# A change to a kernel

A Trainium2 kernel in raw Bass. Each change is traced through the code before it is run; then its result is given, and at the end why.

## The inputs

From the reference program:

~~~python
D_MODEL = 1024
BATCH = 1
SEQ = 256
DEPTH = 2
N_MIXERS = 2
N_A = (DEPTH + 1) // N_MIXERS
N_B = DEPTH // N_MIXERS
S5_WIDTH = D_MODEL
S5_GROUP = 16
S5_GROUPS = S5_WIDTH // S5_GROUP
S5_STATE = 64
S5_CHUNK = 128
S5_DT_MIN = 1e-3
S5_DT_MAX = 1e-1
N_HEADS = 8
HEAD_DIM = D_MODEL // N_HEADS
ATTN_WIDTH = N_HEADS * HEAD_DIM
MOBA_BLOCK = 256
MOBA_TOPK = 3
Q_BLOCK = 128
ROPE_THETA = 500000.0
ROT_DIM = HEAD_DIM // 4
D_FF = 2816
MACARON_WEIGHT = 0.5
EPS = 1e-6
GRID_W = 64
HEAD_DIM_2 = 64
ROPE_THETA_2 = 10000.0
NEG_INF = -1e30
A_HEADS = 8
A_KV_HEADS = 2
B_HEADS = 8
B_BRANCHES = ((128, 1), (512, 4), (2048, 16))
NUM_BUCKETS = 32
REL_MAX_DISTANCE = 1024
C_HEADS = 16
C_Q_RANK = 256
C_KV_RANK = 128
C_NOPE_DIM = 64
C_ROPE_DIM = 32
C_V_DIM = 64
D_FF_2 = 4 * D_MODEL
A_Q_W = A_HEADS * HEAD_DIM_2
A_KV_W = A_KV_HEADS * HEAD_DIM_2
B_W = B_HEADS * HEAD_DIM_2
AB_IN_W = A_Q_W + 2 * A_KV_W + 3 * B_W
AB_OUT_IN = A_Q_W + B_W
C_QK_DIM = C_NOPE_DIM + C_ROPE_DIM
def setup_inputs(seed=0):
    out = dict(first_inputs(seed))
    for name, value in second_inputs(seed + 1).items():
        if name != "x":
            out[name + "_2"] = value
    return out
def setup_inputs(seed=0):
    import zlib
    import numpy as np
    out = dict(_drawn_inputs(seed))
    spreads = {}
    factors = {'ffn_norm': 3.06,
     'mix_norm': 4.856,
     's5_a_re': 8.0,
     'moba_q_norm': 8.0,
     'moba_k_norm': 8.0,
     'norm_mix_g_2': 7.587,
     'norm_mlp_g_2': 2.716,
     'a_q_norm_g_2': 8.0,
     'a_k_norm_g_2': 8.0,
     'rel_bias_2': 3.854,
     'c_q_norm_g_2': 8.0,
     'c_kv_norm_g_2': 8.0,
     'final_norm_g_2': 2.713}
    for name, (base, spread) in spreads.items():
        noise = np.random.default_rng([zlib.crc32(name.encode()), seed]).standard_normal(out[name].shape)
        drawn = base * np.exp(spread * noise) if base else spread * noise
        out[name] = __import__('jax').numpy.asarray(drawn.astype(out[name].dtype))
    for name, factor in factors.items():
        out[name] = (out[name] * factor).astype(out[name].dtype)
    return out
~~~

## The kernel

This version passes the check below. Parts that the changes do not touch are left out, as marked.

~~~python
from contextlib import ExitStack
import numpy as np
import concourse.bass as bass
from concourse import mybir
ALU = mybir.AluOpType
ACT = mybir.ActivationFunctionType
AX = mybir.AxisListType
F32 = mybir.dt.float32
F32R = mybir.dt.float32r
BF16 = mybir.dt.bfloat16
P = 128
T = 256
TT = T // P
D = 1024
KT = D // P
CH = 2048
EPS = 1e-6
NSLOT = 3
NROW = 3
FFN_IT = 2816 // (2 * P)
MLP_IT = 4096 // (2 * P)
BODY = 6
NP_S5 = 32
# ... lines 24 to 30 stand in the diff
FIRST = {}
N_CHUNKS = 0
for _name, _n in STAGES:
    FIRST[_name] = N_CHUNKS
# ... lines 35 to 47 left out
C_ID = C_A + 3 * NP_S5
# ... lines 49 to 55 left out
def build(nc, wstream, xT, params, tgain, s5b, s5c, causal, onehot, logn, relb, out, scratch,
# ... lines 57 to 59 left out
    def S(name):
        if name not in sems:
            sems[name] = ctx.enter_context(nc.semaphore(name))
        return sems[name]
# ... lines 64 to 72 left out
    with ctx:
# ... lines 74 to 120 left out
        yhi = sb("yhi", [P, KT, T], F32R)
        ylo = sb("ylo", [P, KT, T], F32R)
# ... lines 123 to 126 left out
        vtok = sb("vtok", [P, TT, D])
# ... lines 128 to 134 left out
        nmx = sb("nmx", [P, 4, TT])
        rs = sb("rs", [P, 4, TT])
        rinv = sb("rinv", [P, 4, TT])
        moving_at()
        lg_at = at[0]
        lg = [sb(f"lg{b}", [P, TT, T]) for b in range(2)]
        pm = [sb(f"pm{b}", [P, TT, T]) for b in range(2)]
        pT = [sb(f"pT{b}", [P, TT, T]) for b in range(2)]
        assert at[0] <= nc.sbuf_usable_end, at[0]
        pm4 = pm + [sb(f"pm{2 + b}", [P, TT, T], where=tk_at + 2048 * b) for b in range(2)]
# ... lines 145 to 150 left out
        mask = sb("mask", [P, TT, T], where=qT_at + 8192)
        biasA = sb("biasA", [P, 5, 384], where=qT_at + 8192)
        biasB = sb("biasB", [P, 3, 384], where=kT_at + 8192)
# ... lines 154 to 157 left out
        ps = ctx.enter_context(nc.psum_tensor("ps", [P, 8, 512], F32))
        block = ctx.enter_context(nc.Block())
        ident = par[:, C_ID:C_ID + P]
# ... lines 161 to 167 left out
        whi_b = [whi[:, s, :].rearrange("p (k m) -> p k m", k=KT) for s in range(NSLOT)]
        wlo_b = [wlo[:, s, :].rearrange("p (k m) -> p k m", k=KT) for s in range(NSLOT)]
# ... lines 170 to 175 left out
        def bank2(b):
            return ps[:, b, :].rearrange("p (m t) -> p m t", m=2)
        def both(v):
            return v.unsqueeze(1).to_broadcast([P, 2, T])
        def half_bank(b, m):
            return ps[:, b, m * T:(m + 1) * T]
# ... lines 182 to 187 left out
        def turn(e, j):
            return e[:, 4 * j:4 * j + 4, :].unsqueeze(1).to_broadcast([P, 2, 4, NC])
        def four(b):
            return ps[:, b, :].rearrange("p (i r c) -> p i r c", i=2, r=4)
        GLU_BANKS, OUT_BANKS = (6, 7, 0, 1), (4, 5, 2, 3)
        def row(dst, W=256, norm=None, rope=None, v=None, dup=False, rev=False):
# ... lines 194 to 201 left out
        TOK = {
# ... lines 203 to 209 left out
        for st, rows in TOK.items():
# ... lines 211 to 215 left out
        HEADS = {
            "moba": [dict(q=qT[:, i, :], k=kT[:, i, :], v=128 * i, tile=i, row=0, dv=128, scale=128 ** -0.5,
                          bias="mask") for i in range(8)],
            "ab": [dict(q=qT[64 * (i % 2):64 * (i % 2) + 64, i // 2, :], k=kT[64 * (i % 2):64 * (i % 2) + 64, i // 4, :],
                        v=64 * (i // 4), tile=i // 2, row=64 * (i % 2), dv=64, scale=64 ** -0.5, bias=None)
                   for i in range(8)]
            + [dict(q=qT[64 * (i % 2):64 * (i % 2) + 64, 4 + i // 2, :],
                    k=kT[64 * (i % 2):64 * (i % 2) + 64, 2 + i // 2, :],
                    v=128 + 64 * i, tile=4 + i // 2, row=64 * (i % 2), dv=64, scale=64 ** -0.5, bias=i) for i in range(8)],
# ... lines 225 to 231 stand in the diff
        def odd_on_vector(hs, p):
            return all(hd["bias"] is None for hd in hs[2 * p:2 * p + 6])
        def n_keys(hd, t):
            return (t + 1) * P if hd["bias"] == "mask" else T
# ... lines 236 to 266 left out
        def _(sp):
            def load(n, i, slot):
                if i is not None or n >= NSLOT:
                    sp.wait_ge(S("wlo_ready"), at_iter(n - NSLOT + 1, NSLOT, i))
                src = wstream[n] if i is None else wstream[bass.ds(i * NSLOT + n, 1)].rearrange("o p c -> (o p) c")
# ... lines 272 to 357 left out
        def _(pool):
            n_chain = [0]
            def chain(ins):
                n_chain[0] += 1
                ins.then_inc(S("pool_chain"), 1)
                pool.wait_ge(S("pool_chain"), n_chain[0])
# ... lines 364 to 375 left out
            def token_rows(st):
                rows = [c for c in TOK[st] if c["dst"]]
# ... lines 378 to 403 left out
                for n, c in enumerate(rows):
# ... lines 405 to 407 left out
                    if n + 1 < len(rows) and c["norm"] and rows[n + 1]["norm"]:
                        roots(rows[n + 1])
                    if c["rope"]:
# ... lines 411 to 420 stand in the diff
                for p in range(KT):
                    b = slice(2 * (p % 2), 2 * (p % 2) + 2)
                    pool.wait_ge(S(st + "_exp"), 4 * p + 4)
                    chain(pool.tensor_tensor(rinv[:, b, :], rs[:, b, :],
                                             power[:, 1:2].unsqueeze(2).to_broadcast([P, 2, TT]), ALU.pow))
                    for s in (2 * p, 2 * p + 1):
                        x = pm4[s % 4]
                        pool.tensor_tensor(x[:, :, :], x[:, :, :],
                                           rinv[:, s % 4, :].unsqueeze(2).to_broadcast([P, TT, T]), ALU.mult)\
                            .then_inc(S(st + "_pn"), 1)
# ... lines 431 to 446 left out
            while m < NC:
                w = min(m, NC - 1 - m)
                rows = min(NP_S5, 512 // max(w, 1))
# ... lines 450 to 487 left out
            def add_turned(j):
# ... lines 489 to 492 left out
                pool.tensor_tensor(a[:, 0], a[:, 0], o[:, 1], ALU.add).then_inc(S("s5_a"), 1)
                pool.tensor_tensor(a[:, 1], a[:, 1], o[:, 0], ALU.subtract).then_inc(S("s5_a"), 1)
            def states(j):
                a, o = p1[j % 2], p2[j % 2]
                pool.wait_ge(S("s5_p"), j + 1)
                pool.tensor_tensor(a[:, 0], a[:, 0], o[:, 1], ALU.subtract).then_inc(S("s5_h"), 1)
                pool.tensor_tensor(a[:, 1], a[:, 1], o[:, 0], ALU.add).then_inc(S("s5_h"), 1)
            def load_k():
                pool.wait_ge(S("s5_kstored"), 64)
                pool.wait_ge(S("s5_kcleared"), 1)
                for g in range(2):
                    for l in range(NPH):
                        row = 64 * g + 16 * l
# ... lines 506 to 514 left out
            norm_scale(2)
            norm_scale(3)
            pool.dma_start(tg[:, :], tgain).then_inc(S("tg_loaded"), 16)
            pool.dma_start(mask[:, :, :], causal).then_inc(S("mask_loaded"), 16)
            norm_scale(4)
            token_rows("moba")
            for b in range(2):
                chain(pool.memset(pm[b][:, 0, P:T], 0.0))
            normalise("moba")
            norm_scale(5)
            pool.dma_start(rb[:, :], relb).then_inc(S("rb_loaded"), 16)
            pool.dma_start(oh[:, :], onehot).then_inc(S("rb_loaded"), 16)
            pool.dma_start(lgn[:, :], logn).then_inc(S("rb_loaded"), 16)
            norm_scale(6)
            pool.wait_ge(S("bvec_ready"), 1)
# ... lines 530 to 532 left out
            for hd in range(8):
                dst = biasA[:, hd, :] if hd < 5 else biasB[:, hd - 5, :]
                src = bass.AP(scratch.tensor, hd * 512, [[1, P], [1, 384]])
                pool.dma_start(dst, src).then_inc(S("bias_loaded"), 16)
# ... lines 537 to 541 left out
            pool.tensor_copy(kT[64:96, 1:16, :], kT[64:96, 0:1, :].to_broadcast([32, 15, T])).then_inc(S("mla_krs"), 1)
# ... lines 543 to 545 left out
        def _(pe):
            def mm(o, l, r, first, last):
                return pe.matmul(o, l, r, start=first, stop=last, skip_group_check=True)
            def mm3(o, lhi, llo, rhi, rlo, first, last):
                mm(o, lhi, rhi, first, False)
                mm(o, lhi, rlo, False, False)
                return mm(o, llo, rhi, False, last)
            def chunk_ready(n, i):
                pe.wait_ge(S("wlo_ready"), at_iter(n + 1, BODY, i))
            def settle(bank, c=0):
                mm(ps[0:32, bank, c:c + 64], zrow[0:1, 0:32], zrow[0:1, 0:64], True, True)
            def proj(n, i, bank, operand=None, wait_k=None, first_k=0, stop_k=None, after_fp32=False,
                     between=False):
                ohi, olo = operand or (xhi, xlo)
                slot = n % NSLOT
                chunk_ready(n, i)
                if after_fp32:
                    settle(bank)
                for m in range(2 if stop_k is None else 1):
                    if between and m == 1:
                        settle(bank, T)
                    for k in range(first_k if m == 0 else 0, stop_k or KT):
                        if m == 0 and wait_k:
                            pe.wait_ge(*wait_k(k))
                        w = slice(m * P, (m + 1) * P)
                        last = mm3(half_bank(bank, m), whi_b[slot][:, k, w], wlo_b[slot][:, k, w],
                                   ohi[:, k, :], olo[:, k, :], k == 0, k == KT - 1)
                if stop_k is None:
                    last.then_inc(S("w_used"), 1)
            def proj_first(n, bank, wait_k, operand=None):
                ohi, olo = operand or (xhi, xlo)
                slot = n % NSLOT
# ... lines 578 to 670 left out
            def s5():
# ... lines 672 to 715 left out
                def read_out(j):
# ... lines 717 to 722 left out
                    for r in range(4):
# ... lines 724 to 727 left out
                        for ri in range(2):
                            for g in range(2):
                                rows = slice(64 * g, 64 * g + 64)
# ... lines 731 to 734 left out
                def glu_part(q, ks):
                    n, bank = F + 4 + q, GLU_BANKS[q]
                    slot = n % NSLOT
# ... lines 738 to 774 left out
            def transposes(st, c):
                n = c["n_dst"]
                b, bank = n % NROW, 2 + n % 2
                pe.wait_ge(*tk_ready(st, c))
                if n >= 2:
                    pe.wait_ge(S(st + "_rowT"), n - 1)
                src = tsq[b] if c["dup"] else tk[b]
# ... lines 782 to 789 left out
            def project_rows(st):
                F, k = FIRST[st], NORM_OF[st]
                rows = TOK[st]
                waiting = []
                for c in rows:
# ... lines 795 to 800 stand in the diff
                        start_stage(k)
                        stats(k, tok=True)
                        if st == "ab":
                            dilated_rows()
                    if len(waiting) == NROW or (waiting and not c["dst"]):
                        transposes(st, waiting.pop(0))
                    if c["dst"]:
# ... lines 808 to 819 stand in the diff
                        pe.wait_ge(S(st + "_ptc"), s - 1)
                    for kt in range(TT):
                        for t in range(TT):
# ... lines 823 to 886 stand in the diff
                        pe.wait_ge(S(st + ("_ptc_even", "_ptc_odd")[s % 2]), s // 2)
                    for kt in range(TT):
                        for t in range(TT):
                            last = pe.transpose(ps[:, 2 + s % 2, kt * T + t * P:kt * T + (t + 1) * P],
                                                pm4[s % 4][:, t, kt * P:(kt + 1) * P], ident)
                    last.then_inc(S(st + "_pt"), 1)
                def pv(p):
                    pe.wait_ge(S(st + "_ptc_even"), p + 1)
                    pe.wait_ge(S(st + "_ptc_odd"), p + 1)
                    if p >= 2:
                        pe.wait_ge(S(st + "_olo"), p - 1)
                    for kt in range(TT):
                        for s in (2 * p, 2 * p + 1):
                            hd = hs[s]
                            last = pe.matmul(ps[hd["row"]:hd["row"] + 64, 4 + p % 2, 0:T],
# ... lines 902 to 915 stand in the diff
                    pe.wait_ge(S("mla_vc"), 4)
                    pe.wait_ge(S("mla_krs"), 1)
                else:
# ... lines 919 to 943 stand in the diff
                pe.wait_ge(S("rb_loaded"), 48)
                pe.matmul(ps[0:8, 1, :], rb[:, :], oh[:, :], start=True, stop=True).then_inc(S("bvec_sum"), 1)
            def mla_up():
                F = FIRST["mla"] + 2
                def up(u):
                    n = F + u // 2
                    slot = n % NSLOT
# ... lines 951 to 983 left out
                def keys():
                    chunk_ready(F + 2, None)
                    slot = (F + 2) % NSLOT
# ... lines 987 to 992 left out
                def values(tt):
                    slot = (F + 2) % NSLOT
                    pe.wait_ge(S("mla_qtok"), 2 * (2 + tt) + 2)
                    t = slice(tt * P, (tt + 1) * P)
                    for half in range(2):
# ... lines 998 to 1000 left out
                        last.then_inc(S("mla_v") if (tt, half) != (1, 1) else S("w_used"), 1)
# ... lines 1002 to 1016 left out
            ffn("ffn0")
            s5()
# ... lines 1019 to 1025 stand in the diff
            mlp("mlp0")
            project_rows("mla")
            mla_up()
            attention_pairs("mla", (0, 1, 6, 7))
# ... lines 1030 to 1037 left out
        def _(act):
            def split_hi(n, i=None):
                slot = n % NSLOT
                act.wait_ge(S(f"raw_landed{slot}"), at_iter(16 * (n // NSLOT + 1), 16 * BODY // NSLOT, i))
                if i is not None or n >= NSLOT:
                    act.wait_ge(S("w_used"), at_iter(n - NSLOT + 1, BODY, i))
                act.copy(whi[:, slot, :], raw[:, slot, :]).then_inc(S("whi_ready"), 1)
# ... lines 1045 to 1060 left out
            def out_projection(st, F):
                for q in range(3):
                    split_hi(F + q + 2)
                x_high(NORM_OF[st] + 1, before_last=lambda: split_hi(F + 5))
# ... lines 1065 to 1082 left out
            def spread():
# ... lines 1084 to 1086 left out
                for r in range(2):
                    for g in range(2):
                        rows = slice(64 * g, 64 * g + 64)
# ... lines 1090 to 1136 left out
            def s5():
# ... lines 1138 to 1168 left out
                for q in range(4):
                    if q in (1, 2):
                        split_hi(F + 4 + q + 2)
                    act.wait_ge(S("w_used"), F + 4 + q + 1)
                    if q:
                        act.wait_ge(S("s5_us"), q)
                    act.activation(gs[:, :, :], bank2(GLU_BANKS[q]), ACT.Sigmoid).then_inc(S("s5_sig"), 1)
                    if q == 2:
                        split_hi(F + 9)
# ... lines 1178 to 1183 stand in the diff
                def evacuate(c):
                    q, bank = c["q"], 4 + c["q"] % 3
                    act.wait_ge(S("w_used"), F + q + 1)
                    if q == 0:
                        act.wait_ge(S("rtok_ready"), ("moba", "ab", "mla").index(st) + 1)
# ... lines 1189 to 1204 left out
                    if c["v"]:
# ... lines 1206 to 1209 left out
                        last.then_inc(S(st + "_evac"), 1)
                def turned(c):
                    n = c["n_dst"]
                    bank = 2 + n % 2
                    kind, i0 = c["dst"]
                    act.wait_ge(S(st + "_rowt"), n + 1)
                    if kind in "qk":
                        dst, src = (qT if kind == "q" else kT)[:, i0:i0 + 2, :], bank2(bank)
                        if c["rev"]:
                            dst, src = dst.rearrange("p m (t c) -> p (m t) c", t=TT), reversed_tiles(src)
                        if kind == "q":
                            turned_row = act.activation(dst, src, ACT.Copy, scale=HEADS[st][0]["scale"])
                        else:
                            turned_row = act.copy(dst, src)
                        turned_row.then_inc(S(st + "_rowT"), 1)
                    elif kind == "cq":
                        act.copy(cqhi[:, :, :], bank2(bank)).then_inc(S("mla_cqhi"), 1)
                    else:
                        act.copy(ckhi[:, :], half_bank(bank, 0)).then_inc(S("mla_ckhi"), 1)
                        act.copy(kT[64:96, 0, :], half_bank(bank, 1)[64:96]).then_inc(S("mla_kr"), 1)
                for q, c in enumerate(TOK[st]):
                    split_hi(F + q + 2)
                    if q == 0:
# ... lines 1233 to 1238 stand in the diff
                    if c["dst"]:
                        waiting.append(c)
                if st == "mla":
# ... lines 1242 to 1288 stand in the diff
                        act.wait_ge(S(st + "_pv"), s // 2 - 1)
                    dst = pT4[s % 4][:, :, :]
                    if hs[s]["bias"] is None:
                        turned_copy = act.copy(dst, bank2(2 + s % 2))
                    else:
                        turned_copy = act.copy(dst.rearrange("p m (t c) -> p (m t) c", t=TT), reversed_tiles(bank2(2 + s % 2)))
                    turned_copy.then_inc(S(st + ("_ptc_even", "_ptc_odd")[s % 2]), 1)
# ... lines 1296 to 1313 stand in the diff
                out_projection(st, F + len(TOK[st]) + (3 if st == "mla" else 0))
            def mla_up():
                F = FIRST["mla"] + 2
                def queries(u):
                    for tt in range(TT):
                        if tt == 1 and u % 2 == 1:
                            act.wait_ge(S("w_used"), F + u // 2 + 1)
# ... lines 1321 to 1327 left out
                def turned_unit(u):
                    for m in range(2):
                        act.wait_ge(S("mla_qt"), 2 * u + m + 1)
                        act.activation(qT[0:96, 4 * u + 2 * m:4 * u + 2 * m + 2, :], bank2(4 + 2 * (u % 2) + m)[0:96],
                                       ACT.Copy, scale=HEADS["mla"][0]["scale"]).then_inc(S("mla_qTc"), 1)
                queries(0)
                queries(1)
                for b in range(4):
                    act.wait_ge(S("mla_kn"), b + 1)
                    for hf in range(2):
                        act.copy(kT[0:64, 4 * b + hf:4 * b + hf + 3:2, :], bank2(4 + b)[64 * hf:64 * hf + 64])\
                            .then_inc(S("mla_knc"), 1)
# ... lines 1340 to 1370 left out
            act.activation(Q["dt"], log_dt, ACT.Exp).then_inc(S("s5_exponentials"), 1)
            split_hi(2)
            act.wait_ge(S("s5_arguments"), 1)
            act.activation(Q["mag"], Q["x"], ACT.Exp).then_inc(S("s5_exponentials"), 1)
# ... lines 1375 to 1377 left out
            split_hi(3)
            ffn("ffn0")
            s5()
# ... lines 1381 to 1387 stand in the diff
            mlp("mlp0")
            project_rows("mla")
            mla_up()
            attention_pairs("mla")
# ... lines 1392 to 1408 left out
        def _(dve):
            n_chain = [0]
            def chain(ins):
                n_chain[0] += 1
                ins.then_inc(S("dve_chain"), 1)
                dve.wait_ge(S("dve_chain"), n_chain[0])
            def split_lo(n, i=None):
                slot = n % NSLOT
# ... lines 1417 to 1423 left out
            def advance(k, scale, banks, landed, before=lambda b: None, phased=False):
                for b in range(4):
# ... lines 1426 to 1428 left out
                    if phased:
                        for m in range(2):
                            hm = h[:, 2 * b + m, :].rearrange("p (t i) -> p t i", i=NPH)
                            add = dve.tensor_tensor(hm, half_bank(banks[b], m).rearrange("p (i t) -> p t i", i=NPH), hm,
# ... lines 1433 to 1534 left out
            def out_projection(st, F, banks, phased=False):
                advance(NORM_OF[st] + 1, 1.0, banks, lambda b: (S("w_used"), F + b + 1),
                        before=lambda b: split_lo(F + b + 2), phased=phased)
# ... lines 1538 to 1579 left out
            def s5():
# ... lines 1581 to 1651 left out
                for q in range(4):
# ... lines 1653 to 1658 left out
                    dve.tensor_tensor(us[:, :, :], sq[:, t, :], gs[:, :, :], ALU.mult).then_inc(S("s5_us"), 1)
                    dve.wait_ge(S("s5_yhi"), q + 1)
# ... lines 1661 to 1669 stand in the diff
                        dve.wait_ge(S("rb_loaded"), 48)
                        dve.tensor_tensor(bvec[:, :], ps[0:8, 1, :], lgn[:, :], ALU.add).then_inc(S("bvec_ready"), 1)
# ... lines 1672 to 1683 left out
                    for t in range(TT):
                        for hd in range(hn):
# ... lines 1686 to 1738 stand in the diff
                        dve.wait_ge(S(st + "_pv"), s // 2 - 1)
                    dve.tensor_copy(pT4[s % 4][:, :, :], bank2(3)).then_inc(S(st + "_ptc_odd"), 1)
                def out_low(p):
# ... lines 1742 to 1753 stand in the diff
                        out_low(p - 1)
                    if st == "mla" and p == 3:
                        split_lo(F + len(TOK[st]) + 4)
                out_low(KT - 1)
                out_projection(st, F + len(TOK[st]) + (3 if st == "mla" else 0), o_banks)
            def mla_up():
# ... lines 1760 to 1763 left out
                dve.tensor_tensor(cklo[:, :], half_bank(3, 0), ckhi[:, :], ALU.subtract).then_inc(S("mla_cklo"), 1)
# ... lines 1765 to 1772 left out
                for m in range(4):
                    if m < 3:
                        dve.wait_ge(S("mla_v"), m + 1)
                    else:
                        dve.wait_ge(S("w_used"), F + 3)
                    dve.tensor_copy(vtok[:, m // 2, 512 * (m % 2):512 * (m % 2) + 512], ps[:, m, :])\
                        .then_inc(S("mla_vc"), 1)
# ... lines 1780 to 1798 left out
            ffn("ffn0")
            s5()
# ... lines 1801 to 1807 stand in the diff
            mlp("mlp0")
            project_rows("mla")
            mla_up()
            attention_pairs("mla", (0, 1, 6, 7))
# ... lines 1812 to 1849 left out
def kernel(**inputs):
# ... lines 1851 to 1860 left out
    turned = np.arange(D).reshape(KT, 4, 2, 16).transpose(0, 2, 3, 1).reshape(D)
# ... lines 1862 to 1908 left out
    scratch = nc.dram_tensor("bias_rows", (8, 512), F32, kind="Internal").ap()
# ... lines 1910 to 1915 left out
~~~

## The check

Each version is built for the chip and then run in the instruction-level simulator with its race detector on. The run must end, and the outputs must be finite and agree with the reference within bounds. A version can fail by a data race, a semaphore race, a deadlock, NaN or inf, wrong values, a read of memory that it has not written, or a refusal by the build. The simulator fills memory that was never written with NaN and refuses most reads of bytes that still belong to an earlier tile. The race detector takes semaphore waits and drains, with what follows from them, as order. Queue order serves between TensorE's matmuls and transposes, except in the row-tile case below; on another engine it does not order a compute instruction's write after an earlier compute instruction's read, whatever the distance. It also counts as data races, when nothing orders them, two engines on one PSUM bank and 32-partition quadrant, reads included; two matmuls from different row tiles of one tiling mode into one bank and quadrant; and two Pool instructions in which different Q7 cores both read or both write the same 16 partitions, the cores being counted from each operand's start partition. A wait on an engine's compute instruction covers its earlier compute instructions. Most reads of SBUF or PSUM bytes last written under another tensor's name are refused, padding included.

## Change 1, to the kernel above

~~~diff
--- before.py
+++ after.py
@@ -24,7 +24,7 @@
 NPH = 4
 NC = T // NPH
 NEG = -1e30
-AB_ORDER = (0, 3, 1, 4, 2, 5, 6, 7, 8)
+AB_ORDER = (0, 3, 2, 4, 1, 5, 6, 7, 8)
 PI = 3.1415925
 STAGES = [("ffn0", 3 * FFN_IT), ("s5", 12), ("ffn1", 3 * FFN_IT), ("ffn2", 3 * FFN_IT), ("moba", 16),
           ("ffn3", 3 * FFN_IT), ("ab", 13), ("mlp0", 2 * MLP_IT), ("mla", 9), ("mlp1", 2 * MLP_IT)]
@@ -225,7 +225,8 @@
             "mla": [dict(q=qT[0:96, i, :], k=kT[0:96, i, :], v=64 * i, tile=i // 2, row=64 * (i % 2), dv=64,
                          scale=96 ** -0.5, bias=None) for i in range(16)],
         }
-        SCORE_BANKS = (0, 1, 6, 7)
+        SCORE_BANKS = (0, 1, 7, 6)
+        AHEAD = {"moba": 3, "ab": 2}
         for hs in HEADS.values():
             for n, hd in enumerate(hs):
                 hd["n_bias"] = sum(x["bias"] is not None for x in hs[:n])
@@ -411,10 +412,10 @@
                         turn_pairs(c)
             def normalise(st):
                 for s in range(len(HEADS[st])):
-                    b = s % 2
+                    b = s % 4
                     pool.wait_ge(S(st + "_exp"), 2 * s + 2)
                     chain(pool.tensor_tensor(rinv[:, b, :], rs[:, b, :], power[:, 1:2].to_broadcast([P, TT]), ALU.pow))
-                    pool.tensor_tensor(pm[b][:, :, :], pm[b][:, :, :],
+                    pool.tensor_tensor(pm4[b][:, :, :], pm4[b][:, :, :],
                                        rinv[:, b, :].unsqueeze(2).to_broadcast([P, TT, T]), ALU.mult)\
                         .then_inc(S(st + "_pn"), 1)
             def normalise_pairs(st):
@@ -795,6 +796,8 @@
                     q = c["q"]
                     if q >= 3:
                         pe.wait_ge(*evacuated(st, rows[q - 3]))
+                    if q == len(rows) - 1 and st in AHEAD:
+                        scores_ahead(st)
                     proj_tok(F + q, 4 + q % 3, c["W"] + (c["v"][1] if c["v"] and c["dst"] else 0),
                              wait_k=x_wait(k) if q == 0 else None)
                     if q == 0:
@@ -808,12 +811,40 @@
                         waiting.append(c)
                 for c in waiting[:1] if st == "mla" else waiting:
                     transposes(st, c)
-            def attention(st, o_banks):
+            def scores(st, heads):
+                hs = HEADS[st]
+                for s in heads:
+                    if s >= 4:
+                        pe.wait_ge(S(st + "_exp"), 2 * (s - 3))
+                for t in range(TT):
+                    for s in heads:
+                        w = n_keys(hs[s], t)
+                        last = pe.matmul(ps[:, SCORE_BANKS[s % 4], t * T:t * T + w],
+                                         hs[s]["q"][:, t * P:(t + 1) * P], hs[s]["k"][:, 0:w],
+                                         start=True, stop=True, skip_group_check=True)
+                        if t == TT - 1:
+                            last.then_inc(S(st + "_sc"), 1)
+            def out_part(st, FO, bank, m, k0, k1):
+                slot = FO % NSLOT
+                w = slice(m * P, (m + 1) * P)
+                for k in range(k0, k1):
+                    pe.wait_ge(S(st + "_olo"), k + 1)
+                    last = mm3(half_bank(bank, m), whi_b[slot][:, k, w], wlo_b[slot][:, k, w],
+                               yhi[:, k, :], ylo[:, k, :], k == 0 and m == 0, k == KT - 1)
+                return last
+            def scores_ahead(st):
+                if st == "ab":
+                    pe.wait_ge(S("bvec_ready"), 1)
+                pe.wait_ge(S(st + "_rowT"), 6 if st == "moba" else 3)
+                if st == "moba":
+                    for s in range(3):
+                        scores(st, (s,))
+                else:
+                    scores(st, (0, 1))
+            def attention_heads(st, o_banks):
                 F, hs = FIRST[st], HEADS[st]
                 n = len(hs)
-                FO = F + len(TOK[st]) + (3 if st == "mla" else 0)
-                def head_ready(k):
-                    return S(st + "_olo"), k + 1
+                FO = F + len(TOK[st])
                 def turn(s):
                     pe.wait_ge(S(st + "_pn"), s + 1)
                     if s >= 2:
@@ -823,64 +854,45 @@
                             if n_keys(hs[s], t) <= kt * P:
                                 continue
                             last = pe.transpose(ps[:, 2 + s % 2, kt * T + t * P:kt * T + (t + 1) * P],
-                                                pm[s % 2][:, t, kt * P:(kt + 1) * P], ident)
+                                                pm4[s % 4][:, t, kt * P:(kt + 1) * P], ident)
                     last.then_inc(S(st + "_pt"), 1)
                 def pv(s):
                     hd = hs[s]
                     pe.wait_ge(S(st + "_ptc"), s + 1)
-                    if hd["tile"] >= 2:
-                        pe.wait_ge(S(st + "_olo"), hd["tile"] - 1)
+                    if s >= 2:
+                        pe.wait_ge(S(st + "_olo"), s - 1)
                     for kt in range(TT):
-                        q0 = kt * P if hd["bias"] == "mask" else 0
-                        o = ps[hd["row"]:hd["row"] + hd["dv"], 4 + hd["tile"] % 2, q0:T]
-                        last = pe.matmul(o, vtok[:, kt, hd["v"]:hd["v"] + hd["dv"]], pT[s % 2][:, kt, q0:T],
-                                         start=kt == 0, stop=kt == TT - 1, skip_group_check=True)
+                        last = pe.matmul(ps[:, 4 + s % 2, kt * P:T], vtok[:, kt, hd["v"]:hd["v"] + P],
+                                         pT[s % 2][:, kt, kt * P:T], start=kt == 0, stop=kt == TT - 1,
+                                         skip_group_check=True)
                     last.then_inc(S(st + "_pv"), 1)
-                def scores(s):
-                    hd = hs[s]
-                    if s >= 2:
-                        pe.wait_ge(S(st + "_exp"), 2 * (s - 1))
-                    for t in range(TT):
-                        w = n_keys(hd, t)
-                        last = pe.matmul(ps[:, s % 2, t * T:t * T + w], hd["q"][:, t * P:(t + 1) * P], hd["k"][:, 0:w],
-                                         start=True, stop=True, skip_group_check=True)
-                    last.then_inc(S(st + "_sc"), 1)
-                if st == "mla":
-                    pe.wait_ge(S("mla_qTc"), 8)
-                    pe.wait_ge(S("mla_knc"), 8)
-                    pe.wait_ge(S("mla_vc"), 4)
-                    pe.wait_ge(S("mla_krs"), 1)
-                else:
-                    pe.wait_ge(S(st + "_rowT"), sum(c["dst"] is not None for c in TOK[st]))
-                    pe.wait_ge(S(st + "_evac"), sum(c["v"] is not None for c in TOK[st]))
-                    if st == "ab":
-                        pe.wait_ge(S("bvec_ready"), 1)
-                for s in range(n + 3):
-                    if s < n:
-                        scores(s)
-                    if 0 <= s - 2 < n:
-                        turn(s - 2)
-                    if 0 <= s - 3 < n:
-                        pv(s - 3)
-                    if s >= n and s < n + 2:
-                        k0, k1 = ((0, 4), (4, 6))[s - n]
-                        proj(FO, None, o_banks[0], operand=(yhi, ylo), wait_k=head_ready, first_k=k0, stop_k=k1)
-                for q in range(4):
-                    proj(FO + q, None, o_banks[q], operand=(yhi, ylo), wait_k=head_ready if q == 0 else None,
-                         first_k=6 if q == 0 else 0)
+                if st not in AHEAD:
+                    pe.wait_ge(S(st + "_rowT"), KT)
+                    for s in range(3):
+                        scores(st, (s,))
+                pe.wait_ge(S(st + "_rowT"), KT)
+                pe.wait_ge(S(st + "_evac"), sum(c["v"] is not None for c in TOK[st]))
+                for s in range(n):
+                    turn(s)
+                    if s >= 1:
+                        pv(s - 1)
+                    if s + 3 < n:
+                        scores(st, (s + 3,))
+                    if s == n - 2:
+                        chunk_ready(FO, None)
+                        out_part(st, FO, o_banks[0], 0, 0, 4)
+                    if s == n - 1:
+                        out_part(st, FO, o_banks[0], 1, 0, 4)
+                pv(n - 1)
+                out_part(st, FO, o_banks[0], 0, 4, 7)
+                out_part(st, FO, o_banks[0], 1, 4, 7)
+                out_part(st, FO, o_banks[0], 0, 7, 8)
+                out_part(st, FO, o_banks[0], 1, 7, 8).then_inc(S("w_used"), 1)
+                for q in range(1, 4):
+                    proj(FO + q, None, o_banks[q], operand=(yhi, ylo))
             def attention_pairs(st, o_banks):
                 F, hs = FIRST[st], HEADS[st]
                 FO = F + len(TOK[st]) + (3 if st == "mla" else 0)
-                def scores(p):
-                    if p >= 2:
-                        pe.wait_ge(S(st + "_exp"), 4 * (p - 1))
-                    for t in range(TT):
-                        for s in (2 * p, 2 * p + 1):
-                            last = pe.matmul(ps[:, SCORE_BANKS[s % 4], t * T:(t + 1) * T],
-                                             hs[s]["q"][:, t * P:(t + 1) * P], hs[s]["k"][:, 0:T],
-                                             start=True, stop=True, skip_group_check=True)
-                            if t == TT - 1:
-                                last.then_inc(S(st + "_sc"), 1)
                 def turn(s):
                     pe.wait_ge(S(st + "_pn"), s + 1)
                     if s >= 2:
@@ -902,14 +914,6 @@
                                              vtok[:, kt, hd["v"]:hd["v"] + 64], pT4[s % 4][:, kt, :],
                                              start=kt == 0, stop=kt == TT - 1, skip_group_check=True)
                     last.then_inc(S(st + "_pv"), 1)
-                def out_part(m, k0, k1):
-                    slot = FO % NSLOT
-                    w = slice(m * P, (m + 1) * P)
-                    for k in range(k0, k1):
-                        pe.wait_ge(S(st + "_olo"), k + 1)
-                        last = mm3(half_bank(o_banks[0], m), whi_b[slot][:, k, w], wlo_b[slot][:, k, w],
-                                   yhi[:, k, :], ylo[:, k, :], k == 0 and m == 0, k == KT - 1)
-                    return last
                 if st == "mla":
                     pe.wait_ge(S("mla_qTc"), 8)
                     pe.wait_ge(S("mla_knc"), 8)
@@ -919,25 +923,26 @@
                     pe.wait_ge(S(st + "_rowT"), sum(c["dst"] is not None for c in TOK[st]))
                     pe.wait_ge(S(st + "_evac"), sum(c["v"] is not None for c in TOK[st]))
                     pe.wait_ge(S("bvec_ready"), 1)
-                scores(0)
-                scores(1)
+                if st not in AHEAD:
+                    scores(st, (0, 1))
+                scores(st, (2, 3))
                 for p in range(KT):
                     if p + 2 < KT:
-                        scores(p + 2)
+                        scores(st, (2 * p + 4, 2 * p + 5))
                     turn(2 * p)
                     if p >= 1:
                         pv(p - 1)
                     turn(2 * p + 1)
                     if p == KT - 2:
                         chunk_ready(FO, None)
-                        out_part(0, 0, 3)
+                        out_part(st, FO, o_banks[0], 0, 0, 3)
                     if p == KT - 1:
-                        out_part(1, 0, 3)
+                        out_part(st, FO, o_banks[0], 1, 0, 3)
                 pv(KT - 1)
-                out_part(0, 3, 7)
-                out_part(1, 3, 7)
-                out_part(0, 7, 8)
-                out_part(1, 7, 8).then_inc(S("w_used"), 1)
+                out_part(st, FO, o_banks[0], 0, 3, 7)
+                out_part(st, FO, o_banks[0], 1, 3, 7)
+                out_part(st, FO, o_banks[0], 0, 7, 8)
+                out_part(st, FO, o_banks[0], 1, 7, 8).then_inc(S("w_used"), 1)
                 for q in range(1, 4):
                     proj(FO + q, None, o_banks[q], operand=(yhi, ylo))
             def dilated_rows():
@@ -1019,7 +1024,7 @@
             ffn("ffn1")
             ffn("ffn2")
             project_rows("moba")
-            attention("moba", (6, 7, 0, 1))
+            attention_heads("moba", (0, 1, 6, 7))
             ffn("ffn3")
             project_rows("ab")
             attention_pairs("ab", (0, 1, 6, 7))
@@ -1178,6 +1183,19 @@
                     act.wait_ge(S("s5_us"), q + 1)
                     act.copy(yhi[:, 2 * q:2 * q + 2, :], us[:, :, :]).then_inc(S("s5_yhi"), 1)
                 out_projection("s5", F + 8)
+            def exponents(st, s):
+                hd = HEADS[st][s]
+                act.wait_ge(S(st + "_nmx"), s + 1)
+                if s >= 4:
+                    act.wait_ge(S(st + "_pt"), s - 3)
+                for t in range(TT):
+                    w = n_keys(hd, t)
+                    if hd["bias"] is None:
+                        src = ps[:, SCORE_BANKS[s % 4], t * T:t * T + w]
+                    else:
+                        src = lg[s % 2][:, t, 0:w]
+                    act.activation(pm4[s % 4][:, t, 0:w], src, ACT.Exp, bias=nmx[:, s % 4, t:t + 1],
+                                   accum_out=rs[:, s % 4, t:t + 1]).then_inc(S(st + "_exp"), 1)
             def project_rows(st):
                 F, k = FIRST[st], NORM_OF[st]
                 waiting = []
@@ -1233,6 +1251,9 @@
                         root(k)
                     if st == "mla" and q == 1:
                         turned(waiting.pop(0))
+                    if q == len(TOK[st]) - 1:
+                        for s in range(AHEAD.get(st, 0)):
+                            exponents(st, s)
                     evacuate(c)
                     if len(waiting) == NROW or (waiting and not c["dst"]):
                         turned(waiting.pop(0))
@@ -1242,47 +1263,29 @@
                     split_hi(F + 4)
                 for c in waiting:
                     turned(c)
-            def attention(st):
-                F, hs = FIRST[st], HEADS[st]
-                n = len(hs)
-                for s in range(n + 3):
-                    if 0 <= s - 2 < n:
-                        m = s - 2
-                        act.wait_ge(S(st + "_pt"), m + 1)
-                        if m >= 2:
-                            act.wait_ge(S(st + "_pv"), m - 1)
-                        act.copy(pT[m % 2][:, 0, :], half_bank(2 + m % 2, 0))
-                        act.copy(pT[m % 2][:, 1, P:T], half_bank(2 + m % 2, 1)[:, P:T]).then_inc(S(st + "_ptc"), 1)
-                    if 0 <= s - 3 < n:
-                        m = s - 3
-                        hd = hs[m]
-                        if hd["row"] + hd["dv"] == P:
-                            act.wait_ge(S(st + "_pv"), m + 1)
-                            act.copy(yhi[:, hd["tile"], :], ps[:, 4 + hd["tile"] % 2, 0:T]).then_inc(S(st + "_ohi"), 1)
-                    if s < n:
-                        b, hd = s % 2, hs[s]
-                        act.wait_ge(S(st + "_nmx"), s + 1)
-                        if s >= 2:
-                            act.wait_ge(S(st + "_pt"), s - 1)
-                        for t in range(TT):
-                            w = n_keys(hd, t)
-                            act.activation(pm[b][:, t, 0:w], lg[b][:, t, 0:w], ACT.Exp, bias=nmx[:, b, t:t + 1],
-                                           accum_out=rs[:, b, t:t + 1]).then_inc(S(st + "_exp"), 1)
-                out_projection(st, F + len(TOK[st]) + (3 if st == "mla" else 0))
+            def attention_heads(st):
+                n = len(HEADS[st])
+                def turned(s):
+                    act.wait_ge(S(st + "_pt"), s + 1)
+                    if s >= 2:
+                        act.wait_ge(S(st + "_pv"), s - 1)
+                    act.copy(pT[s % 2][:, 0, :], half_bank(2 + s % 2, 0))
+                    act.copy(pT[s % 2][:, 1, P:T], half_bank(2 + s % 2, 1)[:, P:T]).then_inc(S(st + "_ptc"), 1)
+                def out_high(s):
+                    act.wait_ge(S(st + "_pv"), s + 1)
+                    act.copy(yhi[:, s, :], ps[:, 4 + s % 2, 0:T]).then_inc(S(st + "_ohi"), 1)
+                for s in range(AHEAD.get(st, 0), 3):
+                    exponents(st, s)
+                for s in range(n):
+                    turned(s)
+                    if s >= 1:
+                        out_high(s - 1)
+                    if s + 3 < n:
+                        exponents(st, s + 3)
+                out_high(n - 1)
+                out_projection(st, FIRST[st] + len(TOK[st]))
             def attention_pairs(st):
                 F, hs = FIRST[st], HEADS[st]
-                def exponents(s):
-                    hd = hs[s]
-                    act.wait_ge(S(st + "_nmx"), s + 1)
-                    if s >= 4:
-                        act.wait_ge(S(st + "_pt"), s - 3)
-                    for t in range(TT):
-                        if hd["bias"] is None:
-                            src = ps[:, SCORE_BANKS[s % 4], t * T:(t + 1) * T]
-                        else:
-                            src = lg[s % 2][:, t, :]
-                        act.activation(pm4[s % 4][:, t, :], src, ACT.Exp, bias=nmx[:, s % 4, t:t + 1],
-                                       accum_out=rs[:, s % 4, t:t + 1]).then_inc(S(st + "_exp"), 1)
                 def turned(s):
                     act.wait_ge(S(st + "_pt"), s + 1)
                     if s >= 4:
@@ -1296,18 +1299,18 @@
                 def out_high(p):
                     act.wait_ge(S(st + "_pv"), p + 1)
                     act.copy(yhi[:, p, :], ps[:, 4 + p % 2, 0:T]).then_inc(S(st + "_ohi"), 1)
-                for s in range(4):
-                    exponents(s)
+                for s in range(AHEAD.get(st, 0), 4):
+                    exponents(st, s)
                 for p in range(KT):
                     turned(2 * p)
                     if p + 2 < KT:
-                        exponents(2 * p + 4)
+                        exponents(st, 2 * p + 4)
                     if p >= 1:
                         out_high(p - 1)
                     if not odd_on_vector(hs, p):
                         turned(2 * p + 1)
                     if p + 2 < KT:
-                        exponents(2 * p + 5)
+                        exponents(st, 2 * p + 5)
                     if st == "mla" and p == 3:
                         split_hi(F + len(TOK[st]) + 4)
                 out_high(KT - 1)
@@ -1381,7 +1384,7 @@
             ffn("ffn1")
             ffn("ffn2")
             project_rows("moba")
-            attention("moba")
+            attention_heads("moba")
             ffn("ffn3")
             project_rows("ab")
             attention_pairs("ab")
@@ -1661,9 +1664,38 @@
                     dve.tensor_tensor(ylo[:, t, :], us[:, :, :], yhi[:, t, :], ALU.subtract).then_inc(S("s5_ylo"), 1)
                 split_lo(F + 9)
                 out_projection("s5", F + 8, OUT_BANKS, phased=True)
+            def maxima(st, s):
+                hd, b = HEADS[st][s], s % 4
+                src = bank2(SCORE_BANKS[b])
+                dve.wait_ge(S(st + "_sc"), s + 1)
+                if s >= 4:
+                    dve.wait_ge(S(st + "_exp"), 2 * (s - 3))
+                if hd["bias"] is not None:
+                    if hd["n_bias"] == 0:
+                        dve.wait_ge(S("mask_loaded" if st == "moba" else "bias_loaded"), 16 if st == "moba" else 128)
+                    if hd["n_bias"] >= 2:
+                        dve.wait_ge(S(st + "_exp"), 2 * (s - 1))
+                    for t in range(TT):
+                        i, w = hd["bias"], n_keys(hd, t)
+                        if i == "mask":
+                            add = mask[:, t, 0:w]
+                        else:
+                            add = (biasA[:, i, :] if i < 5 else biasB[:, i - 5, :])[:, P - P * t:P - P * t + T]
+                        dve.tensor_tensor(lg[s % 2][:, t, 0:w], src[:, t, 0:w], add, ALU.add).then_inc(S(st + "_lg"), 1)
+                    dve.wait_ge(S(st + "_lg"), 2 * hd["n_bias"] + 2)
+                    src = lg[s % 2][:, :, :]
+                if hd["bias"] == "mask":
+                    for t in range(TT):
+                        reduced = dve.reduce_max(nmx[:, b, t:t + 1], src[:, t, 0:n_keys(hd, t)], AX.X, negate=True)
+                else:
+                    reduced = dve.reduce_max(nmx[:, b, :], src, AX.X, negate=True)
+                reduced.then_inc(S(st + "_nmx"), 1)
             def project_rows(st):
                 F, k = FIRST[st], NORM_OF[st]
                 for q, c in enumerate(TOK[st]):
+                    if q == len(TOK[st]) - 1:
+                        for s in range(AHEAD.get(st, 0)):
+                            maxima(st, s)
                     split_lo(F + q + 2)
                     if st == "ab" and q == 0:
                         dve.wait_ge(S("bvec_sum"), 1)
@@ -1686,53 +1718,23 @@
                             x = tk[b][:, t, hd * w:(hd + 1) * w]
                             dve.scalar_tensor_tensor(out=x, in0=x, scalar=trr[b][:, t, hd:hd + 1], in1=tg[:, g:g + w],
                                                      op0=ALU.mult, op1=ALU.mult).then_inc(S(st + "_normed"), 1)
-            def attention(st, o_banks):
-                F, hs = FIRST[st], HEADS[st]
-                n = len(hs)
-                for s in range(n + 3):
-                    if s < n:
-                        b, hd = s % 2, hs[s]
-                        dve.wait_ge(S(st + "_sc"), s + 1)
-                        if s >= 2:
-                            dve.wait_ge(S(st + "_exp"), 2 * (s - 1))
-                        if s == 0:
-                            dve.wait_ge(S("mask_loaded"), 16)
-                        for t in range(TT):
-                            w = n_keys(hd, t)
-                            dve.tensor_tensor(lg[b][:, t, 0:w], ps[:, b, t * T:t * T + w], mask[:, t, 0:w], ALU.add)\
-                                .then_inc(S(st + "_lg"), 1)
-                        dve.wait_ge(S(st + "_lg"), 2 * s + 2)
-                        for t in range(TT):
-                            reduced = dve.reduce_max(nmx[:, b, t:t + 1], lg[b][:, t, 0:n_keys(hd, t)], AX.X, negate=True)
-                        reduced.then_inc(S(st + "_nmx"), 1)
-                    if 0 <= s - 3 < n and hs[s - 3]["row"] + hs[s - 3]["dv"] == P:
-                        tile = hs[s - 3]["tile"]
-                        dve.wait_ge(S(st + "_ohi"), tile + 1)
-                        dve.tensor_tensor(ylo[:, tile, :], ps[:, 4 + tile % 2, 0:T], yhi[:, tile, :], ALU.subtract)\
-                            .then_inc(S(st + "_olo"), 1)
-                out_projection(st, F + len(TOK[st]) + (3 if st == "mla" else 0), o_banks)
+            def attention_heads(st, o_banks):
+                n = len(HEADS[st])
+                def out_low(s):
+                    dve.wait_ge(S(st + "_ohi"), s + 1)
+                    dve.tensor_tensor(ylo[:, s, :], ps[:, 4 + s % 2, 0:T], yhi[:, s, :], ALU.subtract)\
+                        .then_inc(S(st + "_olo"), 1)
+                for s in range(AHEAD.get(st, 0), 3):
+                    maxima(st, s)
+                for s in range(n):
+                    if s + 3 < n:
+                        maxima(st, s + 3)
+                    if s >= 1:
+                        out_low(s - 1)
+                out_low(n - 1)
+                out_projection(st, FIRST[st] + len(TOK[st]), o_banks)
             def attention_pairs(st, o_banks):
                 F, hs = FIRST[st], HEADS[st]
-                def maxima(s):
-                    hd, b = hs[s], s % 4
-                    bank = SCORE_BANKS[b]
-                    dve.wait_ge(S(st + "_sc"), s + 1)
-                    if s >= 4:
-                        dve.wait_ge(S(st + "_exp"), 2 * (s - 3))
-                    src = bank2(bank)
-                    if hd["bias"] is not None:
-                        i = hd["bias"]
-                        if hd["n_bias"] == 0:
-                            dve.wait_ge(S("bias_loaded"), 128)
-                        else:
-                            dve.wait_ge(S(st + "_exp"), 2 * (s - 1))
-                        row_ = biasA[:, i, :] if i < 5 else biasB[:, i - 5, :]
-                        for t in range(TT):
-                            dve.tensor_tensor(lg[s % 2][:, t, :], ps[:, bank, t * T:(t + 1) * T],
-                                              row_[:, P - P * t:P - P * t + T], ALU.add).then_inc(S(st + "_lg"), 1)
-                        dve.wait_ge(S(st + "_lg"), 2 * hd["n_bias"] + 2)
-                        src = lg[s % 2][:, :, :]
-                    dve.reduce_max(nmx[:, b, :], src, AX.X, negate=True).then_inc(S(st + "_nmx"), 1)
                 def turned_odd(s):
                     dve.wait_ge(S(st + "_pt"), s + 1)
                     if s >= 4:
@@ -1742,12 +1744,12 @@
                     dve.wait_ge(S(st + "_ohi"), p + 1)
                     dve.tensor_tensor(ylo[:, p, :], ps[:, 4 + p % 2, 0:T], yhi[:, p, :], ALU.subtract)\
                         .then_inc(S(st + "_olo"), 1)
-                for s in range(4):
-                    maxima(s)
+                for s in range(AHEAD.get(st, 0), 4):
+                    maxima(st, s)
                 for p in range(KT):
                     if p + 2 < KT:
-                        maxima(2 * p + 4)
-                        maxima(2 * p + 5)
+                        maxima(st, 2 * p + 4)
+                        maxima(st, 2 * p + 5)
                     if odd_on_vector(hs, p):
                         turned_odd(2 * p + 1)
                     if p >= 1:
@@ -1801,7 +1803,7 @@
             ffn("ffn1")
             ffn("ffn2")
             project_rows("moba")
-            attention("moba", (6, 7, 0, 1))
+            attention_heads("moba", (0, 1, 6, 7))
             ffn("ffn3")
             project_rows("ab")
             attention_pairs("ab", (0, 1, 6, 7))
~~~

### Trace

1. The hunks in the diff's order.
 - `AB_ORDER` swaps chunks 1 and 2 in the order of the ab rows.
 - `SCORE_BANKS` becomes (0, 1, 7, 6), and `AHEAD = {"moba": 3, "ab": 2}` is new.
 - Pool `normalise` now works on four slots, `rinv[:, s % 4]` and `pm4[s % 4]`, instead of two.
 - PE `project_rows` calls `scores_ahead(st)` before the last row's projection.
 - PE `attention` becomes `attention_heads`, with shared `scores` and `out_part`; moba's output banks become (0, 1, 6, 7).
 - PE `attention_pairs` uses the shared functions.
 - ACT gets a shared `exponents`, called in the last trip of `project_rows`; `attention_heads` replaces `attention`.
 - DVE gets a shared `maxima`, called at the start of the last trip; `attention_heads` replaces `attention`.

2. Is a score bank still in use when heads run ahead? Row projections use bank `4 + q % 3`, so 4, 5, 6. moba has 16 - 4 = 12 rows, so the last is q = 11 in bank 6; ab has 13 - 4 = 9, so q = 8, also bank 6. Ahead heads of moba take banks 0, 1, 7 and of ab 0, 1. Head 3 takes bank 6, scored in `attention_heads` only after `pe.wait_ge(S(st + "_evac"), ...)`. For ab, bank 1 held `bvec_sum`, and `scores_ahead` waits `bvec_ready` 1. The bank used by `stats` is on left-out lines. Nothing printed conflicts.

3. Do the early scores have their operands? moba waits `_rowT` 6. Heads 0 to 2 need q tiles 0..2 and k tiles 0..2; with four q rows and then k rows of two tiles, six turned rows are all of q and k tiles 0..3. The row table is left out, but the count 6 fits that order. For ab, heads 0 and 1 need q tile 0 and k tile 0; the A widths are 512 for q and 128 each for k and v, so chunk 2 holds k. In the new order 0, 3, 2 it is the third row, which matches `_rowT` 3.

4. Can the engines wait on each other for ever? With moba rows 0..7 having `dst`, PE pops transposes at q = 3, 4, ..., 10, so all eight are issued before q = 11. ACT has the same pops and has finished them before its `exponents` at q = 11. `split_hi(F + 13)` comes first there and needs `w_used` F + 11, chunks up to F + 10, issued by PE before `scores_ahead`. The matching raw load needs only `wlo_ready` F + 11, from `split_lo(F + 10)` at q = 8. DVE stops in `maxima` before `split_lo(F + 13)`, which PE's scores do not need. For ab, five transposes are issued before q = 8, above the 3 required. No cycle appears.

5. Does DVE's `maxima` order its buffers? moba head 0: `_sc` 1, mask 16, two adds to `lg[0]`, wait `_lg` 2, max to `nmx[:, 0]`. Head 2 reuses `lg[0]` after `_exp` 2, meaning head 0's two exponentials. Head 7: `_exp` 8 frees slot 3, `_exp` 12 covers heads up to 5 and so `lg[1]`, then `_lg` 16. PE's `scores(7)` waits `_exp` 8, which follows the DVE reads of head 3's bank. These close.

6. Does head 2's early exponential overwrite a live row? `pm4 = pm + [sb(f"pm{2 + b}", ..., where=tk_at + 2048 * b) ...]`, so slots 2 and 3 lie over the `tk` buffers. In the order of step 3 the eight transposes precede PE's score of head 2; `_sc` 3 leads to `_nmx` 3 and then to ACT's write. A wait on a PE instruction covers its earlier ones, and the Trainium skill's TensorE page says matmuls complete in program order. This write is ordered.

7. Who fills the whole of slots 2 and 3 for moba? `exponents` writes `pm4[s % 4][:, t, 0:w]` with `w = n_keys(hd, t)`, and for a mask head that is (t + 1) * 128. At t = 0 it writes columns 0..127, at t = 1 columns 0..255. The block `[:, 0, 128:256]`, bytes 512..1023 of the slot, is not written by it.

8. Pool's code before `normalise("moba")` is unchanged: `for b in range(2): chain(pool.memset(pm[b][:, 0, P:T], 0.0))`. `pm` is a list of two, so only slots 0 and 1 get zeros. The old `normalise` used only `s % 2`, which those two memsets covered.

9. The new `normalise` by hand. s = 0 and s = 1 read `pm4[0]` and `pm4[1]` in full: exponentials plus zeros. s = 2 waits `_exp` 6, makes `rinv[:, 2]`, then runs `pool.tensor_tensor(pm4[2][:, :, :], pm4[2][:, :, :], ...)`. It reads all 512 columns, including `[:, 0, 128:256]`. s = 3 does the same in `pm4[3]`.

10. Might those bytes have been written under the names `pm2` and `pm3` before? moba is the first attention stage; ab and mla, the other users of `pm4`, come later. Any earlier write in a left-out line would have been covered by the `tk` rows of moba's own projection, the region being `tk_at` onward. So the last writer is another tensor, or nobody. That `turn` skips the block (`n_keys(hs[s], t) <= kt * P`) keeps the values out of the result, but the multiply still reads them as an operand, and such a read is refused.

11. The rest, briefly. `turn` banks 2 and 3 are freed by `_rowT` 8 and then `_ptc`; `pv` banks 4 and 5 by `_evac` and then `_olo`. `out_part` into bank 0 starts at s = 6, after head 4's scores were consumed (`_pn` 7 was met). It starts the accumulation at k = 0, m = 0 only; half 1's columns were marked written by scores, but the `first_mm` clear covers the whole bank, as the Trainium skill's PSUM page states, so half 1 overwrites. These close.

12. Weighing: the hand-offs of the early scores hold on the printed lines, while step 9's read happens on every schedule, at moba head 2. The forecast is a refused read of bytes not written under `pm2`, in Pool's normalise.

Verdict before the run: it reads memory that it has not written, or goes out of bounds (chance of passing: 4 in 100).

### Result

The version read memory that it had not written, or went out of bounds.

~~~text
RuntimeError: Attempt to read data for sbuf tensor pm2_118 (id: 75) accessed memory that's potentially conflicting with
  - tk0_95 (line 70, 
~~~

## Trying a fix

Step 9 found this fault: the refused read is of `pm2_118`, slot 2 at moba head 2, and the conflicting `tk0_95` is step 10's earlier tensor. The message is cut after "line 70". Multiplying only written columns cures slots 2 and 3 without new waits, unlike extra memsets over `tk` in the loop before `normalise`.

~~~diff
--- before.py
+++ after.py
@@ -416,7 +416,9 @@
                     pool.wait_ge(S(st + "_exp"), 2 * s + 2)
                     chain(pool.tensor_tensor(rinv[:, b, :], rs[:, b, :], power[:, 1:2].to_broadcast([P, TT]), ALU.pow))
-                    pool.tensor_tensor(pm4[b][:, :, :], pm4[b][:, :, :],
-                                       rinv[:, b, :].unsqueeze(2).to_broadcast([P, TT, T]), ALU.mult)\
-                        .then_inc(S(st + "_pn"), 1)
+                    for t in range(TT):
+                        x = pm4[b][:, t, 0:n_keys(HEADS[st][s], t)]
+                        scaled = pool.tensor_tensor(x, x, rinv[:, b, t:t + 1].to_broadcast([P, n_keys(HEADS[st][s], t)]),
+                                                    ALU.mult)
+                    scaled.then_inc(S(st + "_pn"), 1)
             def normalise_pairs(st):
                 for p in range(KT):
~~~

Each multiply now covers exactly the columns that `exponents` wrote, and `turn` already skips the remaining block, so nothing unwritten is read. `_pn` still rises once a head, on the second multiply, and its wait covers the first. Reuse of `rinv` stays ordered through `_pn`, `_pt` and `_exp`. The remaining risk is a second fault in the early scores, resting on left-out row tables, bank uses or aliases of `lg`. Chance of passing: 77 in 100.

The patched version passed the check.

The run confirms that the cut multiply clears the refusal and that no second fault shows in the early scores or bank reuse; it was not run on a chip. The patch cures the fault, since the read itself is gone, and adds no wait. It gives up one 512-column multiply for two, of 128 and 256 columns. The two `memset` calls on `pm[b][:, 0, P:T]` now have no reader at moba's printed lines and could go.

## Why change 1 failed

The check's rule decides: most reads of bytes last written under another tensor's name are refused, whatever becomes of the value, and Pool's multiply makes such a read. Before the change, `normalise` used slots 0 and 1 alone, and the two `memset` calls on `pm[b][:, 0, P:T]` gave each block that `exponents` skips a writer under its own name.

On a chip the product of the stale block would be discarded: `turn` skips it (`n_keys(hs[s], t) <= kt * P`), ACT copies only `[:, P:T]` of half 1, and `pv` reads `kt * P:T`. By the code only the checker objects (not run on a chip). `pm3` would be refused next (not run).

The trace in hindsight. The forecast was right, and steps 7 to 9 decided it. The numbers recount, among them `_lg` 16, `w_used` F + 11 and transposes popped at q = 3 to 10. Step 10's open choice, another tensor or nobody, is settled as `tk0` for slot 2. Step 2 left the banks of `stats` open, and steps 3 and 4 took the order of moba's rows from left-out lines; the patched version keeps that schedule and passes.

To carry over. When a rotation grows from two slots to more, check that each initialisation loop covers the new slots. Compare the width that the producer writes with the width that an in-place operation reads, above all where new slots overlay other tensors.
